# Transformer trunk: spatial gating, windowed attention, two gated FFNs, RMS norms

A Trainium2 kernel in Tile, and a series of changes to it. Each change is traced through the code, then its result is given.

The kernel carries a [1024, 1024] activation through a gated spatial-mixing block, windowed attention with a row maximum taken ahead of the scores, and two gated feed-forward layers, with RMS norms between them. Most float32 operands are split into a high and a low F32R part and multiplied on TensorE, and several of the large products are built from seven block products with the sums named in `LEFT` and `RIGHT`. TensorE runs in program order under `tc.manual_schedule`, while VectorE, ScalarE and GpSimd do the splits, norms and block sums. A modelled clock advanced by `tick` and a sorted `pending` list decide where work deferred by `put_off` is traced. Tile pools with tagged rings hold the weights and activations, DRAM tiles hold saved rows and block sums, and Tile derives the semaphores from the traced accesses.

## The inputs

The reference program's inputs, by name, type and shape:

~~~text
x: float32 [1, 1024, 1024]
a_norm_g: float32 [1, 1024]
a_w_in: float32 [1, 1024, 2048]
a_v_norm_g: float32 [1, 1024]
a_w_s: float32 [1, 8, 128, 128]
a_b_s: float32 [1, 8, 128]
a_w_out: float32 [1, 1024, 1024]
kv_norm_g: float32 [1024]
w_kv: float32 [1024, 2048]
b_norm_g: float32 [1, 1024]
b_w_q: float32 [1, 1024, 1024]
b_rel_bias: float32 [1, 16, 257]
b_w_o: float32 [1, 1024, 1024]
f_norm_g: float32 [2, 1024]
f_w_in: float32 [2, 1024, 5632]
f_conv_w: float32 [2, 3, 5632]
f_conv_b: float32 [2, 5632]
f_w_down: float32 [2, 2816, 1024]
final_norm_g: float32 [1024]
~~~

## The kernel

This version passes the check below. Parts that the changes do not touch are left out, as marked.

~~~python
from contextlib import ExitStack
from itertools import chain, cycle
import numpy as np
import concourse.bass as bass
import concourse.tile as tile
from concourse import mybir
from concourse._compat import with_exitstack
F32 = mybir.dt.float32
F32R = mybir.dt.float32r
AF = mybir.ActivationFunctionType
ALU = mybir.AluOpType
AX = mybir.AxisListType
PSUM = bass.MemoryType.PSUM
DRAM = bass.MemoryType.DRAM
P = 128
T = 1024
D = 1024
H = 512
KD = D // P
NB = T // P
FF = 2816
NF = FF // P
NP = NF // 2
NH = 16
START = 64
LAG = 2
EPS = 1e-6
NEG = -1e30
C_AG, C_VG, C_KVG, C_BG, C_FG = 0, 8, 16, 24, 32
C_CW = 48
C_CB = C_CW + 2 * 3 * 2 * NF
C_B256 = C_CB + 2 * 2 * NF
C_N = C_B256 + NH
def f32(ap):
    return ap.bitcast(F32)
@with_exitstack
def trunk(ctx: ExitStack, tc: tile.TileContext, x, a_win, a_wv, a_wst, a_bs, a_wout, w_kv, w_q, w_o,
          f_win, f_wdown, bias, cst, consts, fgain, out):
    nc = tc.nc
    V, S, G = nc.vector, nc.scalar, nc.gpsimd
    ctx.enter_context(tc.manual_schedule(engines={mybir.EngineType.PE}))
    clock, pending, inside = [0.0], [], [False]
    behind = {}
    def tick(n=H):
        clock[0] += max(n / 2400, 0.107) + 0.0025
# ... lines 46 to 50 left out
        inside[0] = False
    def put_off(us, fn):
        pending.append((clock[0] + us, len(pending), fn))
        pending.sort(key=lambda e: e[0])
    def catch_up():
        while pending:
            pending.pop(0)[2]()
    cp = ctx.enter_context(tc.tile_pool(name="cp", bufs=1))
    yp = ctx.enter_context(tc.tile_pool(name="yp", bufs=16))
    wp = ctx.enter_context(tc.tile_pool(name="wp", bufs=4))
    dp = ctx.enter_context(tc.tile_pool(name="dp", bufs=1, space=DRAM))
    psum = {}
    def open_psum(n, bufs, small=4):
        psum["ctx"], psum["n"] = ExitStack(), n
        psum["a"] = psum["ctx"].enter_context(tc.tile_pool(name="pj", bufs=bufs, space=PSUM, reuse_waits="tile"))
        open_small(small)
    def open_small(bufs=4):
        psum["s"] = psum["ctx"].enter_context(tc.tile_pool(name="sm", bufs=bufs, space=PSUM, reuse_waits="tile"))
    raws = {}
    def open_raw(bufs):
        raws["ctx"] = ExitStack()
        raws["p"] = raws["ctx"].enter_context(tc.tile_pool(name="wr", bufs=bufs, reuse_waits="tile"))
    def new_raw(shape, name="raw"):
        raws["n"] = raws.get("n", 0) + 1
        return raws["q" if "q" in raws and raws["n"] % 4 == 0 else "p"].tile(shape, F32, tag="raw", name=name)
    def open_places():
        psum["ctx"], psum["turn"] = ExitStack(), ExitStack()
        psum["up"], psum["gate"] = [None] * 2, [None] * 2
        for i, ctx, side in ((0, "ctx", "right"), (1, "turn", "left")):
            pool = psum[ctx].enter_context(tc.tile_pool(name=f"pl{i}", bufs=1, space=PSUM, side=side, reuse_waits="tile"))
            for n in ("up", "gate"):
                psum[n][i] = pool.tile([P, T], F32, tag=n, name=n)
        psum["banks"] = cycle([psum["gate"][1][:, hs] for hs in halves])
    def close_psum():
        psum["ctx"].close()
    def psA(name):
        return psum["a"].tile([P, psum["n"]], F32, tag="ps", name=name)
    def psS(name):
        if "banks" in psum:
            return next(psum["banks"])
        return psum["s"].tile([P, H], F32, tag="ps", name=name)
    cc = cp.tile([P, C_N], F32, name="cc")
    ident = cp.tile([P, P], F32, name="ident")
    ones = cp.tile([P, P], F32, name="ones")
    mhalf = cp.tile([P, NB], F32, name="mhalf")
# ... lines 96 to 98 left out
    ones_r = cp.tile([P, P], F32R, name="ones_r")
    S.copy(ones_r, ones)
    G.memset(mhalf, -0.5)
    def col(c):
        return cc[:, c:c + 1]
# ... lines 104 to 111 left out
    def new_w():
        return wp.tile([P, H], F32R, tag="whi", name="whi"), wp.tile([P, H], F32R, tag="wlo", name="wlo")
    def load_w(src, gain=None, pool=None, new=None, lo=None, raw=None, at=None):
        raw = new_raw([P, KD, P]) if raw is None else raw
        nc.sync.dma_start(raw, src)
# ... lines 117 to 127 left out
    def proj(ps, w, xs):
        for _ in products(ps, w, xs, range(KD), KD - 1):
            pass
    def products(ps, w, xs, ks, last, first=0):
        wh, wl = w
        n = ps.shape[1]
# ... lines 134 to 147 left out
    def rstd_of(sums, n, pool):
        v = pool.tile([P, NB], F32, tag="st", name="st")
        r = pool.tile([P, NB], F32, tag="st", name="st")
# ... lines 151 to 153 left out
    def spread(r, pool, eng=None):
        bc = psS("bc")
        if eng is S:
            dg = pool.tile([P, 4, P], F32, tag="f", name="dg")
# ... lines 158 to 161 left out
        rr = pool.tile([P, NB], F32R, tag="st", name="rr")
        split(rr[:, 0:4], rr[:, 4:8], r[:, 0:4])
        for n in range(2):
            dg = pool.tile([P, 4, P], F32R, tag="f", name="dg")
# ... lines 166 to 171 left out
    def square_sum(acc, h, m, pool, cs=slice(0, H), apart=False, eng=(2,)):
        if m < 2:
            acc.append(pool.tile([P, H], F32, tag="acc", name="acc", bufs=accs[0]))
            S.activation(acc[m], h, AF.Square)
            return
        sq = pool.tile([P, H], F32, tag="f", name="sq")
# ... lines 178 to 184 left out
        if m == KD - 2 and not (apart and cs.start):
            V.tensor_tensor(a, a, acc[1][:, cs], op=ALU.add)
    def rstd_rows(acc, pool, then, cs=slice(0, H)):
        pt = psS("pm")
        sums = [acc[0][:, cs], *([acc[1][:, cs]] if len(acc) > 2 and cs.start else []), *acc[2:]]
        n = (cs.stop - cs.start) // P
        for k, a in enumerate(sums):
            for i in range(n):
                nc.tensor.matmul(pt[:, i:i + 1], a[:, i * P:(i + 1) * P], ones[:, 0:1], start=k == i == 0,
                                 stop=k == len(sums) - 1, skip_group_check=True)
                tick(0)
        then(rstd_of(pt[:, :n], n, pool))
    def new_y():
        return yp.tile([P, H], F32R, tag="yh", name="yh"), yp.tile([P, H], F32R, tag="yl", name="yl")
# ... lines 199 to 204 left out
    def new_h(pool):
        q = {jt: pool.tile([P, 4, H], F32, name="h%d%d" % jt) for jt in ((0, 1), (1, 0), (1, 1), (0, 0))}
        return q, [Row([q[k // 4, t][:, k % 4, :] for t in range(2)]) for k in range(KD)]
    def norm(h, acc, t, X):
        def scale(r):
            bc = spread(r, npl, S)
            def tile_k(k):
                y = h[k][:, halves[t]]
                V.tensor_tensor(y, y, bc, op=ALU.mult)
                X[f"B{1 + k // 4}{1 + t}"][k % 4] = b = new_y()
                split(*b, y, V if k % 2 else G)
            def sums(k):
                (y11, y12), (y21, y22) = [[h[i][:, hs] for hs in halves] for i in (k, k + 4)]
                V.tensor_tensor(y11, y12, y11, op=ALU.subtract)
                V.tensor_tensor(y12, y22, y12, op=ALU.subtract)
                V.tensor_tensor(y22, y22, y11, op=ALU.subtract)
                G.tensor_tensor(y21, y21, y22, op=ALU.subtract)
            for i in range(KD):
                put_off(0.9 * i, lambda k=(i + 4 * t) % KD: tile_k(k))
            if t:
                for k in range(4):
                    put_off(7.5 + 4.5 * k, lambda k=k: sums(k))
        put_off(9.0 if t else 8.5, lambda: rstd_rows(acc, npl, lambda r: put_off(2.9 if t else 6.0, lambda: scale(r))))
    LEFT = {1: "A11", 2: "A12", 3: "S4", 4: "A22", 5: "S1", 6: "S2", 7: "S3"}
    RIGHT = {1: "B11", 2: "B21", 3: "B22", 4: "T4", 5: "T1", 6: "T2", 7: "T3"}
    tpool, late = {}, []
    def new_x():
        return {n: [None] * 4 for n in ("B12", *RIGHT.values())}
    def new_t():
        return tuple(tpool["p"].tile([P, H], F32R, tag=n, name=n) for n in ("th", "tl"))
    def norm_first(h, acc, gain, X, waits=(4.0, 6.0), lo=None):
        def scale(r):
            bc = spread(r, npl)
            def tile_k(k):
                y = h[k][:, halves[0]]
                V.scalar_tensor_tensor(y, y, col(gain + k), bc, op0=ALU.mult, op1=ALU.mult)
                X["B21" if k >= 4 else "B11"][k % 4] = b = new_y()
                split(*b, y, lo or (V if k % 2 else G))
            for k in range(KD):
                put_off(0.9 * k, lambda k=k: tile_k(k))
        put_off(waits[0], lambda: rstd_rows(acc, npl, lambda r: put_off(waits[1], lambda: scale(r))))
    def norm_second(h, acc, gain, X, wait=3.6):
        def scale(r):
            bc = spread(r, npl, S)
            def ys_of(k):
                return [[h[i][:, hs] for hs in halves] for i in (k, k + 4)]
            def part(n, k, new, y, eng=V):
                X[n][k] = b = new()
                split(*b, y, eng)
            def row(work, parts):
                for k, fn in enumerate(work):
                    fn(k)
                    if k:
                        parts(k - 1)
                parts(len(work) - 1)
            def scaled(k):
                y = h[k][:, halves[1]]
                V.scalar_tensor_tensor(y, y, col(gain + k), bc, op0=ALU.mult, op1=ALU.mult)
            def t1(k):
                (y11, y12), _ = ys_of(k)
                V.tensor_tensor(y11, y12, y11, op=ALU.subtract)
            def t2(k):
                (y11, y12), (y21, y22) = ys_of(k)
                V.tensor_tensor(y12, y22, y12, op=ALU.subtract)
                V.tensor_tensor(y22, y22, y11, op=ALU.subtract)
                (V if k == 3 else G).tensor_tensor(y21, y21, y22, op=ALU.subtract)
            with tc.manual_schedule(engines={mybir.EngineType.DVE}):
                row([scaled] * KD, lambda k: part("B22" if k >= 4 else "B12", k % 4, new_y if k >= 4 else new_t,
                                                  h[k][:, halves[1]], G if k % 2 else V))
                row([t1] * 4, lambda k: part("T1", k, new_y, ys_of(k)[0][0]))
                row([t2] * 4, lambda k: part("T2", k, new_t, ys_of(k)[1][1]))
            late.extend(lambda k=k: part("T3", k, new_t, ys_of(k)[0][1]) for k in range(4))
            late.extend(lambda k=k: part("T4", k, new_t, ys_of(k)[1][0]) for k in range(4))
        put_off(wait, lambda: rstd_rows(acc, npl, lambda r: put_off(3.2, lambda: scale(r))))
    def product(ps, w, xs, first):
        wh, wl = (a.rearrange("p (k c) -> p k c", c=P) for a in w)
        for k in range(4):
# ... lines 282 to 290 left out
    def block_sum(A, n, new, eng):
        if n not in A:
            a, b, op = {"S1": ("A21", "A22", ALU.add), "S2": ("S1", "A11", ALU.subtract),
                        "S3": ("A11", "A21", ALU.subtract), "S4": ("A12", "S2", ALU.subtract)}[n]
            a, b = block_sum(A, a, new, eng), block_sum(A, b, new, eng)
            A[n] = new()
            eng.tensor_tensor(A[n], a, b, op=op)
        return A[n]
    h_ctx = ExitStack()
    hp = h_ctx.enter_context(tc.tile_pool(name="hp", bufs=1, side="right", reuse_waits="tile"))
    npool_ctx = ExitStack()
    npl = npool_ctx.enter_context(tc.tile_pool(name="npl", bufs=3, side="right", reuse_waits="tile"))
    h_all, h = new_h(hp)
    hsave = [dp.tile([KD, P, T], F32, name=f"hsave{i}") for i in range(3)]
    hx = dp.tile([KD, P, T], F32, name="hx")
    ga = {n: [dp.tile([P, H], F32, name=f"ga{n}{k}") for k in range(4)] for n in RIGHT.values()}
    da = {f"S{i}": dp.tile([P, 4, H], F32, name=f"dA{i}") for i in range(1, 5)}
    open_psum(H, 4)
    open_raw(4)
    X = new_x()
    accs[0] = 3
    a_ctx, v_ctx, u_ctx = ExitStack(), ExitStack(), ExitStack()
    a1 = a_ctx.enter_context(tc.tile_pool(name="a1", bufs=1, reuse_waits="tile"))
    a2 = a_ctx.enter_context(tc.tile_pool(name="a2", bufs=2, reuse_waits="tile"))
    cw = v_ctx.enter_context(tc.tile_pool(name="cw", bufs=7, reuse_waits="tile"))
    a8 = v_ctx.enter_context(tc.tile_pool(name="a8", bufs=8, reuse_waits="tile"))
    ax = v_ctx.enter_context(tc.tile_pool(name="ax", bufs=2, reuse_waits="tile"))
    ws = a1.tile([P, KD, 2 * P], F32R, name="ws")
    bsb = a1.tile([P, KD, P], F32, name="bsb")
# ... lines 320 to 322 left out
    class Half:
        def __init__(self, t):
            self.t, self.held = t, None
            self.st = a2.tile([P, 4], F32, tag="xst", name="xst")
            self.st2 = a2.tile([P, 4, 2], F32, tag="xst2", name="xst2")
            self.vst = a2.tile([P, 4, 2], F32, tag="vst", name="vst")
            self.vms = a2.tile([P, 4], F32, tag="vms", name="vms")
            self.xs = [[None] * 2 for _ in range(4)]
        def load(self, j):
            t = self.t
            for i in range(4):
                self.xs[i][j] = a8.tile([P, H], F32, tag="x", name="xt")
                behind["x"] = nc.sync.dma_start(self.xs[i][j], x[t * H + i * P:t * H + (i + 1) * P, halves[j]])
        def arrive(self, k, then=None, fill=None):
# ... lines 337 to 347 left out
            xT = (npl if k % 3 == 2 else ax).tile([P, H], F32, tag="f" if k % 3 == 2 else "xT", name="xT")
# ... lines 349 to 356 left out
        def squares(self, j, blocks):
            for i in blocks:
                junk = npl.tile([P, H], F32, tag="f", name="sq")
# ... lines 360 to 363 left out
        def spread(self):
            rb[self.t] = a2.tile([P, H], F32, tag="rb", name="rb")
# ... lines 366 to 368 left out
        def square(self, c, n):
            junk = npl.tile([P, H], F32, tag="f", name="sq")
            S.activation(junk, vs[self.t][c][:, n, :], AF.Square, accum_out=self.vst[:, n, c:c + 1])
        def norm(self):
            V.tensor_reduce(self.vms, self.vst, axis=AX.X, op=ALU.add)
            vr[self.t] = rstd_of(self.vms, 4, npl)
    class Columns:
        def __init__(self, c):
            self.cs, self.w, self.raw = halves[c], [None] * KD, {}
        def load(self, k, raw=None):
            raw = new_raw([P, 2, H]) if raw is None else raw
            nc.sync.dma_start(raw, a_wv[k * P:(k + 2) * P, self.cs].rearrange("(j p) c -> p j c", p=P))
            self.raw[k], self.raw[k + 1] = raw[:, 0, :], raw[:, 1, :]
        def split(self, k, lo=V):
            self.w[k] = new_w() if k == KD - 1 else tuple(cw.tile([P, H], F32R, tag=n, name=n) for n in ("ch", "cl"))
            split(*self.w[k], self.raw[k], lo)
    def by_tile(ps, t, n, c, ks=range(KD)):
        ns = slice(n * P, (n + 1) * P)
        for k in ks:
# ... lines 388 to 468 left out
    a3 = u_ctx.enter_context(tc.tile_pool(name="a3", bufs=2, reuse_waits="tile"))
    def spatial(g, t):
        vn = npl.tile([P, H], F32, tag="f", name="vn")
        G.tensor_tensor(vn.rearrange("p (n c) -> p n c", c=P), vs[t][g // 4][:, :, g % 4 * P:(g % 4 + 1) * P],
                        vr[t][:, 0:4].unsqueeze(2).broadcast_to([P, 4, P]), op=ALU.mult)
        vh, vl = (a3.tile([P, H], F32R, tag=n, name=n) for n in ("vh", "vl"))
        split(vh, vl, vn)
        put_off(3.0, lambda: mix(g, t, vh, vl))
    def new_g(name="g"):
        return a3.tile([P, H], F32, tag="g", name=name, bufs=11)
    def mix(g, t, vh, vl):
        s = mixed[g, t] = new_g("s")
        for i in range(0, 4, 2):
# ... lines 482 to 492 left out
    def out_sums(m):
        rows = [a3.tile([P, T], F32, tag="sr", name="sr") for _ in range(2)]
        for i in range(2):
            nc.sync.dma_start(rows[i], a_wout[m + 4 * i].rearrange("p k c -> p (k c)"))
        A = {f"A{n + 1}{k + 1}": rows[n][:, halves[k]] for n in range(2) for k in range(2)}
        for n in da:
            nc.sync.dma_start(da[n][:, m, :], block_sum(A, n, lambda: a3.tile([P, H], F32, tag="sd", name="sd", bufs=3), G))
    mixed, x_ = {}, {}
    for i, g in enumerate((0, 4, 1, 5, 2, 6, 3, 7)):
# ... lines 502 to 504 left out
        for t in range(2):
# ... lines 506 to 508 left out
            u = a3.tile([P, H], F32, tag="u", name="u")
# ... lines 510 to 512 left out
        if g < 4:
            B = {}
# ... lines 515 to 525 left out
    def out_a(after):
        psum["ctx"], psum["turn"] = ExitStack(), ExitStack()
        bank = {}
        for b, ctx, side in (("b", "ctx", "right"), ("a", "turn", "left")):
            pool = psum[ctx].enter_context(tc.tile_pool(name=f"po{b}", bufs=1, space=PSUM, side=side, reuse_waits="tile"))
            bank[b] = [pool.tile([P, H], F32, tag=f"o{i}", name="ops") for i in range(4)]
        with tc.tile_pool(name="dxa", bufs=4, reuse_waits="tile") as dx, \
                tc.tile_pool(name="dua", bufs=2, side="right", reuse_waits="tile") as du:
# ... lines 534 to 537 left out
            places = cycle([new_raw] * 4 + [lambda shape: dx.tile(shape, F32, tag="raw", name="raw")] * 4)
            def load(p, what, i):
                r = next(places)([P, 2, H])
                if what == "x":
                    for j in range(2):
                        nc.sync.dma_start(r[:, j, :], ga[RIGHT[p]][i + j])
                elif LEFT[p] in da:
                    nc.sync.dma_start(r, da[LEFT[p]][:, i:i + 2, :])
                else:
                    n, k = (int(c) - 1 for c in LEFT[p][1:])
                    for j in range(2):
                        nc.sync.dma_start(r[:, j, :].rearrange("p (k c) -> p k c", c=P), a_wout[i + j + 4 * n][:, 4 * k:4 * k + 4, :])
                for j in range(2):
                    raw[p, what, i + j] = r[:, j, :]
            def make():
                n = made[0]
                made[0] += 1
                while loads and items.index(loads[0]) < n + 9:
                    load(*loads.pop(0))
                p, what, i = item = items[n]
                parts = new_y() if what == "x" else new_w()
                (x_ if what == "x" else w_)[p, i] = parts
                eng = G if what == "x" and (p in (6, 7, 5, 3) or p == 1 and i % 2) else V
                with tc.issue_after(order[S].ins) if order else ExitStack(), \
                        tc.issue_after(order[V].ins) if order and eng is V else ExitStack():
                    lo = split(*parts, raw.pop(item), eng)
                order[S] = behind[S]
                if eng is V:
                    order[V] = lo
# ... lines 567 to 569 left out
            def whole(p, m, ps):
                (h11, h12), (h21, h22) = ([h[i][:, hs] for hs in halves] for i in (m, m + 4))
                if p == 1:
                    s1[m] = du.tile([P, H], F32, tag="s1", name="s1", bufs=4)
# ... lines 574 to 586 left out
            for n in range(28):
# ... lines 588 to 594 left out
                elif n < 12:
                    for hs in halves:
                        nc.sync.dma_start(h[n - 4][:, hs], hx[n - 4, :, hs])
                ps = bank["a" if p in (1, 2, 4) else "b"][m]
                product(ps, w_[p, m], [x_[p, i] for i in range(4)], p in (1, 6, 5))
# ... lines 600 to 611 left out
    def ffn(l, X):
        gs = {n: dp.tile([P, NP, H], F32, name=f"g{n}{l}") for n in RIGHT.values()}
        ds = {f"S{i}": dp.tile([P, NP, H], F32, name=f"dS{i}{l}") for i in range(1, 5)}
        open_places()
        if l:
            open_raw(3)
            raws["q"], raws["n"] = raws["ctx"].enter_context(tc.tile_pool(name="wq", bufs=1, reuse_waits="tile")), 0
        left = ExitStack()
        tpool["p"] = left.enter_context(tc.tile_pool(name=f"tp{l}", bufs=12, reuse_waits="tile"))
        f = {"a": left.enter_context(tc.tile_pool(name=f"fa{l}", bufs=4, reuse_waits="tile"))}
        right = ExitStack()
        rings = {n: cycle([h_all[jt][:, k:k + w, :].rearrange("p k c -> p (k c)") for k in range(0, 4, w)])
                 for n, jt, w in (("s", (0, 0), 1), ("t", (1, 1), 1), ("ds", (1, 0), 1), ("d", (0, 1), 2))}
        def open_right():
            catch_up()
            npool_ctx.close()
            f["S"] = right.enter_context(tc.tile_pool(name=f"fS{l}", bufs=4, side="right", reuse_waits="tile"))
# ... lines 629 to 633 left out
        steps += [(2, p, None) for p in (2, 6, 5, 7, 3)]
        for j in range(3, NF):
            steps += [(j - (p == 4), p, None) for p in (1, 4, 5, 6, 2, 7, 3)]
        steps.append((NF - 1, 4, None))
        blocks, ready, due, whole = {}, [], [], []
        state = [{"ps": [psum[n][j % 2] for n in ("up", "gate")], "a": [None, None]} for j in range(NF)]
        def load(j):
            raw = [new_raw([P, KD, P]) for _ in range(2)]
            for i in range(2):
                with tc.issue_after(behind["o"].ins) if l and j < 2 else ExitStack():
                    behind["load"] = nc.sync.dma_start(raw[i], f_win[l, i * NF + j])
            flat = [r.rearrange("p k c -> p (k c)") for r in raw]
            blocks[j] = {f"A{i + 1}{k + 1}": flat[i][:, halves[k]] for i in range(2) for k in range(2)}
        def make():
            n = len(ready)
            j, p, x = steps[n]
            if n in shared:
                ready.append(ready[shared[n]])
                return
            if j not in blocks:
                load(j)
                if j > 4 and j % 2 == 0:
                    due.append(j // 2 - 3)
                if j == NF - 1:
                    due.extend(range(j // 2 - 2, NP))
            src = block_sum(blocks[j], p if x else LEFT[p], lambda: f["S"].tile([P, H], F32, tag="S", name="S"), V)
            w = new_w()
            with tc.issue_after(behind["res"].ins) if l and n < 4 else ExitStack():
                split(*w, src)
            ready.append(w)
        def keep(ps):
            s = next(rings["s"])
            behind["s"] = S.copy(s, ps)
            return s
        def conv(j, part):
            src, c = state[j]["ps"][part], part * NF + j
            cw = C_CW + (l * 3) * 2 * NF + c
            state[j]["a"][part] = a = f["a"].tile([P, T], F32, tag="a", name="a")
# ... lines 672 to 675 left out
        def gated(j):
# ... lines 677 to 683 left out
            B = {"B11": b11, "B21": b21, "B22": b22}
# ... lines 685 to 689 left out
        def down_sums(q):
# ... lines 691 to 694 left out
            A = {f"A{n + 1}{k + 1}": rows[k][:, halves[n]] for n in range(2) for k in range(2)}
# ... lines 696 to 746 left out
    def down(l, gs, ds, hold, after, aside={}):
        wd = f_wdown[l].rearrange("(q e p) c -> p q e c", e=2, p=P)
        with tc.tile_pool(name=f"dx{l}", bufs=4, reuse_waits="tile") as dx, \
                tc.tile_pool(name=f"du{l}", bufs=2, side="right", reuse_waits="tile") as du, ExitStack() as entry:
# ... lines 751 to 755 left out
            def load(p, q):
                n = min(2, NP - q)
                g, d = (dx.tile([P, 2, H], F32, tag="raw", name="raw") if (sets[0] % 4 >= 2) != (sets[0] >= 20) else new_raw([P, 2, H])
                        for _ in range(2))
                sets[0] += 1
                src = {1: wd[:, q:q + n, 0, halves[0]], 2: wd[:, q:q + n, 1, halves[0]],
                       4: wd[:, q:q + n, 1, halves[1]]}
                with tc.issue_after(behind["down"].ins) if sets[0] > 1 else ExitStack():
                    nc.sync.dma_start(d[:, :n, :], src[p] if p in src else ds[LEFT[p]][:, q:q + n, :])
                    behind["down"] = nc.sync.dma_start(g[:, :n, :], gs[RIGHT[p]][:, q:q + n, :])
                for i in range(n):
                    raw[p, q + i] = d[:, i, :], g[:, i, :]
            def make():
                p, q = steps[len(ready)]
                if (p, q) not in raw:
                    load(p, q)
                d, g = raw.pop((p, q))
                w, x = None, new_y()
                if l and len(ready) == len(steps) - 1:
                    w = tuple(du.tile([P, H], F32R, tag=n, name=n, bufs=1) for n in ("wlh", "wll"))
                w = w or new_w()
                for parts, src in ((w, d), (x, g)):
                    with tc.issue_after(order[S].ins) if S in order else ExitStack(), \
                            tc.issue_after(order[V].ins):
                        order[V] = split(*parts, src)
                    order[S] = behind[S]
                ready.append((w, x))
            order = {V: behind["turn"]}
            s1, acc = [None] * 4, [[], []]
            def whole(p, m, ps, cs=slice(0, H), sums=None):
                (h11, h12), (h21, h22) = ([h[i][:, hs] for hs in halves] for i in (m, m + 4))
                if p == 1:
                    s1[m] = du.tile([P, H], F32, tag="s1", name="s1", bufs=4)
                    S.copy(s1[m], ps)
                    return
                if p in (6, 7):
                    u = du.tile([P, H], F32, tag="u", name="u")
# ... lines 793 to 851 left out
    def open_h(l):
        nonlocal h_ctx, h_all, h
        h_ctx = ExitStack()
        hp = h_ctx.enter_context(tc.tile_pool(name="hb", bufs=1, side="right", reuse_waits="tile"))
        h_all, h = new_h(hp)
        open_n(l)
    def open_n(l):
        nonlocal npool_ctx, npl
        npool_ctx = ExitStack()
        npl = npool_ctx.enter_context(tc.tile_pool(name=f"nd{l}", bufs=3, side="right", reuse_waits="tile"))
    gs, ds = ffn(0, X)
    open_n(0)
    vd = dp.tile([NB, P, D], F32, name="vd")
    va = {f"S{i}": dp.tile([4, P, H], F32, name=f"vA{i}") for i in range(1, 5)}
    X = {n: [None] * 4 for n in ("B11", "B21", "B12", "B22")}
    def value_rows(n, k, width=KD):
        return w_kv[KD + n:KD + n + width, :, k, :].rearrange("m p c -> p m c")
    held = {}
    def value_load(k):
        held[k] = [vs.tile([P, T], F32, tag="vr", name="vr") for _ in range(2)]
        for j in range(2):
            nc.sync.dma_start(held[k][j].rearrange("p (m c) -> p m c", c=P), value_rows(0, k + 4 * j))
    def value_gain(k):
        rows = held[k]
        for j in range(2):
            S.mul(rows[j], rows[j], col(C_KVG + k + 4 * j))
        held[k] = {f"A{n + 1}{j + 1}": rows[j][:, halves[n]] for n in range(2) for j in range(2)}
    def value_sum(k, n):
        nc.sync.dma_start(va[n][k], block_sum(held[k], n, lambda: vs.tile([P, H], F32, tag="vS", name="vS", bufs=8), G))
    aside = {}
    for k, (load, first) in enumerate(((24, 28), (28, 36), (38, 48), (48, 57))):
        aside.setdefault(load, []).append(lambda k=k: value_load(k))
        aside.setdefault(first - 1, []).append(lambda k=k: value_gain(k))
        for i in range(4):
            aside.setdefault(first + 2 * i, []).append(lambda k=k, i=i: value_sum(k, f"S{i + 1}"))
    with tc.tile_pool(name="vs", bufs=4, side="right", reuse_waits="tile") as vs:
        down(0, gs, ds, hsave[0], lambda t, acc: norm(h, acc, t, X), aside)
    close_psum()
    def weights(p, what, raw=None):
        return load_w(w_q[p] if what == "q" else w_kv[p], C_BG if what == "q" else C_KVG, raw=raw)
    TEES = {"T1": (0, 0), "T2": (1, 1), "T3": (0, 1), "T4": (1, 0)}
    def values():
# ... lines 894 to 896 left out
        x4 = vx.tile([P, 4, H], F32, tag="x", name="x", bufs=1)
        x = [x4[:, m, :] for m in range(4)]
        bank, wv, xt = [None] * 4, {}, {}
        def weight(p, k):
            raw = vx.tile([P, H], F32, tag="raw", name="raw")
            w = wv[p, k] = tuple(vw.tile([P, H], F32R, tag=n, name=n) for n in ("vwh", "vwl"))
# ... lines 903 to 917 left out
        def tee(p, m):
            if RIGHT[p] in TEES:
                xt[p, m] = b = [vt.tile([P, 4, P], F32R, tag=n, name=n) for n in ("vth", "vtl")]
                split(*b, h_all[TEES[RIGHT[p]]][:, :, m * P:(m + 1) * P], G if m % 2 else V)
        def out(n, t, m, ps, b=None):
            c = npl.tile([P, H], F32, tag="acc", name="c", bufs=4)
# ... lines 924 to 948 left out
        for n, (p, m) in enumerate(steps):
            if p in (2, 6, 4) and m == 0:
                yield
            if todo:
# ... lines 953 to 955 left out
            if p not in (2, 7):
                bank[m] = psA("v")
            while RIGHT[p] in X and None in X[RIGHT[p]] or RIGHT[p] in TEES and (p, m) not in xt:
                pending.pop(0)[2]()
            for k, (xh, xl) in enumerate(operand(p, m)):
                wh, wl = wv[p, k]
                for i, (a, b) in enumerate(((xh, wh), (xh, wl), (xl, wh))):
                    nc.tensor.matmul(bank[m], a, b, start=p not in (2, 7) and k == i == 0, stop=k == 3 and i == 2,
                                     skip_group_check=True)
                    tick()
            whole(p, m, bank[m])
    rows = [(slice(0, 64), slice(64, P)), (slice(64, P), slice(0, 64))]
    b0_ctx, bt_ctx = ExitStack(), ExitStack()
    open_raw(3)
    b0 = b0_ctx.enter_context(tc.tile_pool(name="b0", bufs=1, reuse_waits="tile"))
    KS, QE, QS, KM = ([b0.tile([P, T], F32R, name=f"{n}0")] for n in ("ks", "qe", "qs", "km"))
    mr0 = b0.tile([NB, P], F32R, name="mr0")
    def constant_rows(c, places):
        oth = rows[c][1]
        for tl, off in ((QE[c], P), (KM[c], P + T)):
            for hs in halves:
                e = places()
                nc.sync.dma_start(e[oth], consts[oth, off + hs.start:off + hs.stop])
                S.copy(tl[oth, hs], e[oth])
    parts = {(0, what): [dp.tile([P, T], F32, name=f"{what}0{n}") for n in ("hi", "lo")] for what in "qk"}
    def part(what, hi, lo, ps):
# ... lines 982 to 987 left out
    def stage(hd, cs, what="mes"):
# ... lines 989 to 991 left out
        if "e" in what:
            G.memset(f32(QE[c][own.stop % P:own.stop % P + 1, cs]), 0.0)
        for n, dst, src in (("m", KM[c][own], k[0]), ("e", QE[c][own], q[0]), ("s", QS[c][own], q[0]), ("s", QS[c][oth], q[1]),
                            ("s", KS[c][own], k[1]), ("s", KS[c][oth], k[0])):
# ... lines 996 to 998 left out
    class Max:
        def __init__(self, hd, bt, ma, mb, mr, junk):
            self.hd, self.c, self.bt, self.ma, self.mb, self.mr, self.junk = hd, hd % 2, bt, ma, mb, mr, junk
        def block(self, b):
            c, bt, ma, mb = self.c, self.bt, self.ma, self.mb
            q = QE[c][:, b * P:(b + 1) * P]
            n2 = 1 if b == 0 else 2
            k0 = max(b - 4, 0)
            ps = psS("mx")[:, 0:n2 * P]
            nc.tensor.matmul(ps, q, KM[c][:, (b + 1 - n2) * P:(b + 1) * P], start=True, stop=True)
            tick(ps.shape[1])
            V.tensor_tensor_reduce(self.junk()[:, :n2 * P], ps, bt[:, (2 - n2) * P:2 * P], 1.0, -3e38, op0=ALU.add, op1=ALU.max,
                                   accum_out=mb[:, b:b + 1])
            if b >= 2:
                ps = psS("mx")[:, 0:(b - 1 - k0) * P]
                nc.tensor.matmul(ps, q, KM[c][:, k0 * P:(b - 1) * P], start=True, stop=True)
                tick(ps.shape[1])
                V.reduce_max(ma[:, b:b + 1], ps, axis=AX.X)
            if b == NB - 1:
                V.scalar_tensor_tensor(mb[:, 2:], ma[:, 2:], col(C_B256 + self.hd), mb[:, 2:], op0=ALU.add, op1=ALU.max)
        def row(self):
            row = 64 if self.c == 0 else 0
            ps = psS("mr")
# ... lines 1022 to 1030 left out
    with tc.tile_pool(name="vt", bufs=3, reuse_waits="tile") as vt, tc.tile_pool(name="vx", bufs=3, reuse_waits="tile") as vx, \
            tc.tile_pool(name="vw", bufs=6, reuse_waits="tile") as vw:
        w2 = {what: weights(0, what) for what in "qk"}
        put_off(8.0, lambda: constant_rows(0, lambda: npl.tile([P, H], F32, tag="f", name="e")))
# ... lines 1035 to 1042 left out
        for t, _ in enumerate(values()):
# ... lines 1044 to 1048 left out
            for what in "qk":
                ps = psS("qk")
                proj(ps, w2[what], ys[t])
                both = [npl.tile([P, H], F32R, tag="acc", name=f"{what}{n}", bufs=4) for n in ("hi", "lo")]
# ... lines 1053 to 1056 left out
            if t:
                raw1 = new_raw([P, KD, P])
                w1 = {what: weights(1, what, raw1) for what in "qk"}
                put_off(12.0, first_max)
        catch_up()
    npool_ctx.close()
    h_ctx.close()
    osave = dp.tile([2, KD, P, T], F32, name="osave")
    dens = [[[dp.tile([2, H], F32, name=f"{n}{p}{t}") for n in ("den", "rden")] for t in range(2)] for p in range(KD - 1)]
    bt = bt_ctx.enter_context(tc.tile_pool(name="bt", bufs=3, reuse_waits="tile"))
    def operand(p, what, w, t):
        hs = halves[t]
        ps = psP("qkv")
        yield from products(ps, w, ys[t], range(KD), LAST)
        if t == 0:
            parts[p, what] = [bt.tile([P, T], F32R, tag=f"t{n}", name=f"t{n}") for n in ("hi", "lo")]
        part(what, *(a[:, hs] for a in parts[p, what]), ps)
    close_psum()
    LAST = KD - 1
    os_ = [[None] * KD, [None] * KD]
    def psO(name):
        return psum["a"].tile([P, H], F32, tag="po", name=name)
    def psP(name):
        return psum["a"].tile([P, H], F32, tag="pr", name=name)
    def load_o(k, t, pool=None, at=None):
        os_[t][k] = oh, ol = at or (tuple(pool.tile([P, H], F32R, tag=n, name=n, bufs=KD - 3) for n in ("oh", "ol")) if pool
                                    else new_y())
        nc.sync.dma_start(f32(oh), osave[0, k, :, halves[t]])
        behind["o"] = nc.sync.dma_start(f32(ol), osave[1, k, :, halves[t]])
    hr = {}
    with tc.tile_pool(name="b1", bufs=1, reuse_waits="tile") as b1, \
            tc.tile_pool(name="b2", bufs=2, reuse_waits="tile") as b2, \
            tc.tile_pool(name="b3", bufs=3, reuse_waits="tile") as b3:
        for place, n in ((QE, "qe"), (QS, "qs"), (KM, "km"), (KS, "ks")):
            place.append(b1.tile([P, T], F32R, name=f"{n}1"))
        VH, VL = ([(b1 if c else bt).tile([P, NB, P], F32R, name=f"{n}{c}", bufs=1) for c in range(2)] for n in ("vh", "vl"))
        for c in range(2):
            oth = rows[c][1]
            G.memset(f32(VH[c][:, :, oth]), 1.0)
            G.memset(f32(VL[c][:, :, oth]), 0.0)
        def heads():
            order = [(p, what) for p in range(1, KD) for what in "qk"]
# ... lines 1099 to 1104 left out
        def stage_v(hd, wait):
            vh, vl = (v[hd % 2][:, :, rows[hd % 2][0]] for v in (VH, VL))
            nc.sync.dma_start(f32(vl), vd[:, :, hd * 64:(hd + 1) * 64].rearrange("b p c -> p b c"))
            put_off(wait, lambda: split(vh, vl, f32(vl), G))
        def new_max(hd):
            st = [b2.tile([P, NB], F32, tag=n, name=n) for n in ("ma", "mb")]
            return Max(hd, bm.pop(hd), *st, lambda: b2.tile([NB, P], F32R, tag="mr", name="mr", bufs=1),
                       lambda: b1.tile([P, 2 * P], F32, tag="junk", name="junk"))
        def new_bias(n, hd):
            return load_bias(n, hd, b2.tile([P, 2 * P], F32, tag=f"bias{n}", name="bias"))
        marks = [None] * 3
        class Head:
            def __init__(self, hd, bt, done):
                self.hd, self.c, self.bt, self.done = hd, hd % 2, bt, done
                self.po = [None, None]
                self.p = {}
            def score(self, kb):
# ... lines 1122 to 1126 left out
                pf = b3.tile([P, 5 * P], F32, tag="p", name="p")
# ... lines 1128 to 1143 left out
                ph = b3.tile([P, 5 * P], F32R, tag="ph", name="ph")
                pl = b3.tile([P, 5 * P], F32R, tag="pl", name="pl")
# ... lines 1146 to 1148 left out
            def value(self, kb):
                c, (ph, pl) = self.c, self.p.pop(kb)
                q0 = kb * P
                lo_end = q0 + min(5, NB - kb) * P
                for t, (a, b) in enumerate(((q0, min(lo_end, H)), (max(q0, H), lo_end))):
                    if a >= b:
                        continue
                    if self.po[t] is None:
                        self.po[t] = psO("po")
                    r = slice(a - q0, b - q0)
                    d = self.po[t][:, a - t * H:b - t * H]
                    last = kb == (NB - 1 if t else 3)
                    nc.tensor.matmul(d, VH[c][:, kb, :], ph[:, r], start=kb == 0, stop=False, skip_group_check=True)
                    tick(d.shape[1])
                    nc.tensor.matmul(d, VL[c][:, kb, :], ph[:, r], start=False, stop=False, skip_group_check=True)
                    tick(d.shape[1])
                    nc.tensor.matmul(d, VH[c][:, kb, :], pl[:, r], start=False, stop=last, skip_group_check=True)
                    tick(d.shape[1])
                    if last:
                        self.done(c, t, self.po[t])
        class Pair:
# ... lines 1170 to 1172 left out
            def done(self, c, t, po):
                own, oth = rows[c]
                if c == 0:
                    self.o[t] = b2.tile([P, H], F32, tag="o", name="o")
                    self.den[t] = b2.tile([P, H], F32, tag="den", name="den")
# ... lines 1178 to 1191 left out
                elif not stays:
                    oh, ol = (b1.tile([P, H], F32R, tag=n, name=n) for n in ("oh", "ol"))
# ... lines 1194 to 1202 left out
                def turned():
# ... lines 1204 to 1207 left out
                    for i in range(2):
                        nc.sync.dma_start(den[rows[i][0]], r[i].partition_broadcast(64))
                    put_off(waits[1], scale)
                def scale():
                    with tc.issue_after(marks[0].ins):
                        V.tensor_tensor(o, o, den, op=ALU.mult)
                    if stays:
                        os_[t][p] = new_y()
                        split(*os_[t][p], o)
                        return
                    split(oh, ol, o)
                    put_off(2.5 if p < LAST - 1 else 0, store)
# ... lines 1220 to 1227 left out
                few = b2.tile([P, 8], F32, tag="few", name="few")
                nc.sync.dma_start(few.rearrange("p (c a) -> p c a", c=2), dens[p][t][0].rearrange("c (p a) -> p c a", a=4))
                put_off(waits[0], turned)
        open_psum(H, 2)
        tags = cycle(("o", "o", "den", "den"))
        constant_rows(1, lambda: b2.tile([P, H], F32, tag=next(tags), name="e"))
# ... lines 1234 to 1252 left out
        def load_hr(i):
            place = f32(bt.tile([P, T], F32R, tag=("thi", "tlo")[i % 2], name="hr"))
# ... lines 1255 to 1263 left out
        for s in range(NH * NB):
# ... lines 1265 to 1286 left out
            if s in loads:
                m = loads[s]
                with ExitStack() as after:
                    for ins in marks:
                        after.enter_context(tc.issue_after(ins.ins))
                    ws[m] = load_w(w_o[m], new=None if s < ends else new_y, at=None if m < 6 else (QE[0], KM[0]) if m == 7 else
                                   [bt.tile([P, T], F32R, tag=n, name=n) for n in ("thi", "tlo")])
# ... lines 1294 to 1299 left out
            head.score(i)
            waiting.append((head, i))
            if i == 0 and hd + 1 < NH:
                mx = new_max(hd + 1)
                if hd:
                    stage(hd + 1, halves[1])
            if i == LAG + 1 and hd + 1 < NH:
                bs[hd + 1] = new_bias(0, hd + 1)
                if hd + 2 < NH:
                    bm[hd + 2] = new_bias(1, hd + 2)
                stage_v(hd + 1, 6.0)
            if i == 6 and hd + 2 < NH:
                stage(hd + 2, halves[0])
            for _ in range(n // 2):
                next(fill, None)
            if hd + 1 < NH:
                for b in mid.get(i, ()):
                    mx.block(b)
                if i == 5:
                    put_off(1.2, mx.row)
# ... lines 1320 to 1322 left out
            for _ in range(n - n // 2):
                next(fill, None)
            if mx:
                for b in end.get(i, ()):
                    mx.block(b)
        for _ in fill:
            pass
# ... lines 1330 to 1340 left out
    X = new_x()
    with tc.tile_pool(name="wo", bufs=2, reuse_waits="tile") as wop:
        for k in range(3, KD):
            load_o(k, 1, wop)
        for t in range(2):
            acc = []
            for m in range(KD):
                if t == 0:
                    ps = outs.get(m) or psP("wo")
                    for _ in products(ps, ws[m], os_[0], [LAST], LAST, 0 if m in outs else LAST):
                        pass
                    if m == 5:
                        for k in range(KD):
                            nc.sync.dma_start(h[k][:, halves[1]], hsave[1][k, :, halves[1]])
                else:
                    ps = psP("wo")
                    proj(ps, ws[m], os_[t])
                add = V.tensor_tensor(h[m][:, halves[t]], ps, h[m][:, halves[1]] if t else hr[m], op=ALU.add)
                if m == 5:
                    behind["res"] = add
                nc.sync.dma_start(hsave[2][m, :, halves[t]], h[m][:, halves[t]])
                square_sum(acc, h[m][:, halves[t]], m, npl)
# ... lines 1363 to 1375 left out
    def store(n, i, j, o, queue=nc.sync):
        queue.dma_start(out[n * H + i * P:n * H + (i + 1) * P, halves[j]], o)
    def new_o():
        return yp.tile([P, H], F32, tag="yh", name="o")
    gained = []
    def final(n, acc, cs=slice(0, H)):
        if not fg:
            for j in range(2):
                fg.append(yp.tile([P, H], F32, tag="yl", name="fg"))
# ... lines 1385 to 1414 left out
def _pack(w):
    return w.reshape(KD, P, -1, P).transpose(2, 1, 0, 3)
def _cols(v):
    return v.reshape(-1, P).T
# ... lines 1419 to 1459 left out
def kernel(**inputs):
# ... lines 1461 to 1464 left out
    for name, a in arrays_of(inputs).items():
        a = np.ascontiguousarray(a)
        arrays[f"in_{name}"] = a
        args.append(nc.dram_tensor(f"in_{name}", a.shape, mybir.dt.from_np(a.dtype), kind="ExternalInput").ap())
    args.append(nc.dram_tensor("out_0", (T, D), F32, kind="ExternalOutput").ap())
# ... lines 1470 to 1474 left out
~~~

## The check

Each version is built for the chip and then run in the instruction-level simulator with its race detector on. The run must end, and the outputs must be finite and agree with the reference within bounds. A version can fail by a data race (a PSUM bank conflict among them), a semaphore race, a deadlock, NaN or inf, wrong values, a read of memory that it has not written, or a refusal by the build. The simulator fills memory that was never written with NaN and refuses most reads of bytes that still belong to an earlier tile. Tile gives a tile its slot at its first write; tiles of one tag take their slots in the order in which the code first writes them, while other ready work may be reordered; a deadlock over slots is found when the kernel is built.

## Change 1, to the kernel above

This one passes the check and is taken as given; some later changes start from it.

~~~diff
--- before.py
+++ after.py
@@ -22,7 +22,7 @@
 NF = FF // P
 NP = NF // 2
 NH = 16
-START = 64
+START = 56
 LAG = 2
 EPS = 1e-6
 NEG = -1e30
@@ -71,8 +71,7 @@
         raws["ctx"] = ExitStack()
         raws["p"] = raws["ctx"].enter_context(tc.tile_pool(name="wr", bufs=bufs, reuse_waits="tile"))
     def new_raw(shape, name="raw"):
-        raws["n"] = raws.get("n", 0) + 1
-        return raws["q" if "q" in raws and raws["n"] % 4 == 0 else "p"].tile(shape, F32, tag="raw", name=name)
+        return raws["p"].tile(shape, F32, tag="raw", name=name)
     def open_places():
         psum["ctx"], psum["turn"] = ExitStack(), ExitStack()
         psum["up"], psum["gate"] = [None] * 2, [None] * 2
~~~

## Change 2, on top of change 1

~~~diff
--- before.py
+++ after.py
@@ -22,7 +22,7 @@
 NF = FF // P
 NP = NF // 2
 NH = 16
-START = 56
+START = 64
 LAG = 2
 EPS = 1e-6
 NEG = -1e30
@@ -613,8 +613,7 @@
         ds = {f"S{i}": dp.tile([P, NP, H], F32, name=f"dS{i}{l}") for i in range(1, 5)}
         open_places()
         if l:
-            open_raw(3)
-            raws["q"], raws["n"] = raws["ctx"].enter_context(tc.tile_pool(name="wq", bufs=1, reuse_waits="tile")), 0
+            open_raw(4)
         left = ExitStack()
         tpool["p"] = left.enter_context(tc.tile_pool(name=f"tp{l}", bufs=12, reuse_waits="tile"))
         f = {"a": left.enter_context(tc.tile_pool(name=f"fa{l}", bufs=4, reuse_waits="tile"))}
@@ -639,8 +638,7 @@
         def load(j):
             raw = [new_raw([P, KD, P]) for _ in range(2)]
             for i in range(2):
-                with tc.issue_after(behind["o"].ins) if l and j < 2 else ExitStack():
-                    behind["load"] = nc.sync.dma_start(raw[i], f_win[l, i * NF + j])
+                behind["load"] = nc.sync.dma_start(raw[i], f_win[l, i * NF + j])
             flat = [r.rearrange("p k c -> p (k c)") for r in raw]
             blocks[j] = {f"A{i + 1}{k + 1}": flat[i][:, halves[k]] for i in range(2) for k in range(2)}
         def make():
@@ -879,10 +877,10 @@
         nc.sync.dma_start(va[n][k], block_sum(held[k], n, lambda: vs.tile([P, H], F32, tag="vS", name="vS", bufs=8), G))
     aside = {}
     for k, (load, first) in enumerate(((24, 28), (28, 36), (38, 48), (48, 57))):
-        aside.setdefault(load, []).append(lambda k=k: value_load(k))
-        aside.setdefault(first - 1, []).append(lambda k=k: value_gain(k))
+        aside[load] = [lambda k=k: value_load(k)]
+        aside[first - 1] = [lambda k=k: value_gain(k)]
         for i in range(4):
-            aside.setdefault(first + 2 * i, []).append(lambda k=k, i=i: value_sum(k, f"S{i + 1}"))
+            aside[first + 2 * i] = aside.get(first + 2 * i, []) + [lambda k=k, i=i: value_sum(k, f"S{i + 1}")]
     with tc.tile_pool(name="vs", bufs=4, side="right", reuse_waits="tile") as vs:
         down(0, gs, ds, hsave[0], lambda t, acc: norm(h, acc, t, X), aside)
     close_psum()
~~~

The change restores `START` to 64, opens four `wr` buffers for `ffn(1)`, drops the `issue_after` on the first `f_win` loads, and fills `aside` partly by plain assignment. Two things are to be checked: whether the `f_win` loads can take their `wr` slots without the edge to `behind["o"]`, and whether every `value_load`, `value_gain` and `value_sum` stays in `aside`.

`open_raw(4)` gives the ring four slots, and `load(j)` takes two. In the steps `(j - (p == 4), p, None) for p in (1, 4, 5, 6, 2, 7, 3)`, pair j - 2 is last read by its product 4, traced ahead of `load(j)`, so its two slots come back without any later load. `f_win` is a kernel input, and `issue_after` adds only a NoSync issue edge, so dropping it removes no data dependence.

`aside` is filled from (24, 28), (28, 36), (38, 48), (48, 57). Round 0 puts `value_sum(0, "S1")` at 28, and round 1's `aside[load] =` replaces that list. Round 1 puts `value_sum(1, "S2")` at 36 + 2 = 38, and round 2's load replaces it. Round 3's load at 48 replaces `value_sum(2, "S1")`.

The DMA into `va` is the one in `value_sum`. For k = 1, `block_sum` still forms `S2` on chip while making `S4`, but the whole [P, H] row `va["S2"][1]` is never stored. `LEFT` makes `S2` the left factor of product 6, so its weights for k = 1 come from unwritten memory, which the simulator fills with NaN.

Verdict: it produces NaN or inf.

Result: the version produced NaN or inf.

~~~text
NonfiniteError: vA2_6356 has 65536 nan elements, 100%
~~~

## Change 3, on top of change 1

~~~diff
--- before.py
+++ after.py
@@ -22,7 +22,7 @@
 NF = FF // P
 NP = NF // 2
 NH = 16
-START = 56
+START = 64
 LAG = 2
 EPS = 1e-6
 NEG = -1e30
@@ -613,8 +613,7 @@
         ds = {f"S{i}": dp.tile([P, NP, H], F32, name=f"dS{i}{l}") for i in range(1, 5)}
         open_places()
         if l:
-            open_raw(3)
-            raws["q"], raws["n"] = raws["ctx"].enter_context(tc.tile_pool(name="wq", bufs=1, reuse_waits="tile")), 0
+            open_raw(4)
         left = ExitStack()
         tpool["p"] = left.enter_context(tc.tile_pool(name=f"tp{l}", bufs=12, reuse_waits="tile"))
         f = {"a": left.enter_context(tc.tile_pool(name=f"fa{l}", bufs=4, reuse_waits="tile"))}
@@ -639,8 +638,7 @@
         def load(j):
             raw = [new_raw([P, KD, P]) for _ in range(2)]
             for i in range(2):
-                with tc.issue_after(behind["o"].ins) if l and j < 2 else ExitStack():
-                    behind["load"] = nc.sync.dma_start(raw[i], f_win[l, i * NF + j])
+                behind["load"] = nc.sync.dma_start(raw[i], f_win[l, i * NF + j])
             flat = [r.rearrange("p k c -> p (k c)") for r in raw]
             blocks[j] = {f"A{i + 1}{k + 1}": flat[i][:, halves[k]] for i in range(2) for k in range(2)}
         def make():
@@ -1315,7 +1313,7 @@
                 for b in mid.get(i, ()):
                     mx.block(b)
                 if i == 5:
-                    put_off(1.2, mx.row)
+                    put_off(0.5, mx.row)
             if len(waiting) > LAG:
                 h0, b = waiting.pop(0)
                 h0.value(b)
@@ -1339,8 +1337,8 @@
     open_h("b")
     X = new_x()
     with tc.tile_pool(name="wo", bufs=2, reuse_waits="tile") as wop:
-        for k in range(3, KD):
-            load_o(k, 1, wop)
+        for k in range(KD):
+            load_o(k, 1, wop, [(QS, KS)[k][0][:, hs] for hs in halves] if k < 2 else None)
         for t in range(2):
             acc = []
             for m in range(KD):
~~~

The change restores `START`, gives `ffn(1)` four `wr` buffers, drops an `issue_after`, shortens the `mx.row` delay, and loads all eight second-half `os_` rows before the output projection, two into `QS[0]` and `KS[0]`. Two things are to be checked: whether the `wop` rows, all read by each `proj`, fit its `KD - 3` slots, and whether `QS[0]` and `KS[0]` are free by then.

Pool tiles in `load_o` carry `bufs=KD - 3`, so `wop` has 5 slots of `oh` and 5 of `ol`. The loop now covers k = 0 to 7; k = 0 and 1 receive an `at`, which leaves k = 2 to 7, six rows, for the pool. A slot is taken at the row's first write, its DMA, in code order: rows 2 to 6 fill all five, and row 7's DMA waits.

For t = 1, `proj(ps, ws[m], os_[t])` runs over `range(KD)` for m = 0 to 7, so rows 2 to 6 are each held until m = 7 has read them. PE is under `tc.manual_schedule`, so m = 7 stands behind m = 0, and m = 0 reads row 7. Row 7's DMA waits for a slot, the slot for m = 7, m = 7 for m = 0, and m = 0 for row 7's DMA.

`QS[0]` and `KS[0]` were last staged for head 14, in the step loop traced earlier, so Tile orders the new DMAs behind that head's reads. Their pool `b0` is still in use, since `ws[7]` lies in `(QE[0], KM[0])`. The circle over the sixth `oh` and `ol` remains.

Verdict: it deadlocks.

Result: the version deadlocked.

~~~text
DeadlockException: Deadlock detected!
Tile oh_14372 (needed by I-14374, InstDMACopy from kernel.py::1081) is waiting for a slot of tag 'oh' (without tag= or offset=, a tile's tag is its name) of pool 'wo' (bufs=5); all of that tag's slots are held by oh_14352, oh_14356, oh_14360, oh_14364, oh_14368.
Tile ol_14373 (needed by I-14375, InstDMACopy from kernel.py::1082) is waiting for a slot of tag 'ol' (without tag= or offset=, a tile's tag is its name) of pool 'wo' (bufs=5); all of that tag's slots are held by ol_14353, ol_14357, ol_14361, ol_14365, ol_14369.
If the tiles on a line above must be live at the same time, raise bufs= for their tag or give some of them another tag.
  line 1467, in kernel: with tile.TileContext(nc, schedule_with_timeline_sim=True) as tc:
~~~

## Change 4, to the kernel above

~~~diff
--- before.py
+++ after.py
@@ -223,7 +223,7 @@
                 put_off(0.9 * i, lambda k=(i + 4 * t) % KD: tile_k(k))
             if t:
                 for k in range(4):
-                    put_off(7.5 + 4.5 * k, lambda k=k: sums(k))
+                    put_off(7.5 + 2.2 * k, lambda k=k: sums(k))
         put_off(9.0 if t else 8.5, lambda: rstd_rows(acc, npl, lambda r: put_off(2.9 if t else 6.0, lambda: scale(r))))
     LEFT = {1: "A11", 2: "A12", 3: "S4", 4: "A22", 5: "S1", 6: "S2", 7: "S3"}
     RIGHT = {1: "B11", 2: "B21", 3: "B22", 4: "T4", 5: "T1", 6: "T2", 7: "T3"}
@@ -614,8 +614,7 @@
         ds = {f"S{i}": dp.tile([P, NP, H], F32, name=f"dS{i}{l}") for i in range(1, 5)}
         open_places()
         if l:
-            open_raw(3)
-            raws["q"], raws["n"] = raws["ctx"].enter_context(tc.tile_pool(name="wq", bufs=1, reuse_waits="tile")), 0
+            open_raw(4)
         left = ExitStack()
         tpool["p"] = left.enter_context(tc.tile_pool(name=f"tp{l}", bufs=12, reuse_waits="tile"))
         f = {"a": left.enter_context(tc.tile_pool(name=f"fa{l}", bufs=4, reuse_waits="tile"))}
~~~

The change shortens the spacing of the deferred `sums` calls in `norm` from 4.5 to 2.2 and replaces the `wr` and `wq` pools of `ffn(1)` with one four-buffer `wr` pool. Two things are to be checked: whether each `sums(k)` overwrites `h` only after `tile_k` has read it and before `tee` does, and whether the single `wr` ring frees slots in the order `new_raw` needs.

For `t = 1`, `scale` queues the eight `tile_k` calls at 0 to 6.3 and `sums(k)` at 7.5, 9.7, 11.9 and 14.1. `pending` is sorted by time and popped from the front, so every `tile_k` of that half is traced first. From its own call, half 0 reaches `tile_k(k + 4)` after 8.5 + 6.0 + 0.9(k + 4) = 18.1 + 0.9k, while half 1 reaches `sums(k)` after 9.0 + 2.9 + 7.5 + 2.2k = 19.4 + 2.2k, so both halves are scaled and split before they are overwritten. In the kernel above, which passes, `tee` reads the results after the sums; three of the sums move earlier by 2.3, 4.6 and 6.9 and the first stays, so none moves towards a `tee`.

In the kernel above, `raws["n"] % 4 == 0` sends tiles 4, 8, 12 to the one `wq` slot and the others to the three `wr` slots. Now `"q"` is never set, and `ffn(1)` and `down(1)` draw on four `wr` slots, as many as before. Both shapes, [P, KD, P] and [P, 2, H], take 4 KiB per partition, so the footprint stays 16 KiB.

Verdict: it passes the check.

Result: the version passed the check.
